# A change to a kernel

A Trainium2 kernel in Tile. Each change is traced through the code before it is run; then its result is given, and at the end why.

## The reference

~~~python
import jax, jax.numpy as jnp
from jax import lax
import numpy as np
D_MODEL = 2048
BATCH = 1
SEQ = 512
DEPTH = 1
CTX_LEN = 256
GRID_W = 64
N_HEADS = 8
N_KV_HEADS = 2
HEAD_DIM = 128
GROUP = N_HEADS // N_KV_HEADS
ATTN_WIDTH = N_HEADS * HEAD_DIM
KV_WIDTH = N_KV_HEADS * HEAD_DIM
CONV_WIDTH = D_MODEL - ATTN_WIDTH
CONV_GROUPS = 16
CONV_K = 3
IN_WIDTH = ATTN_WIDTH + 2 * KV_WIDTH + 3 * CONV_WIDTH
D_FF = 5632
ROPE_THETA = 10000.0
ROPE_AXIS_DIM = HEAD_DIM // 2
Q_BLOCK = 128
EPS = 1e-6
N_MOD = 6
kernel_name = "hybrid_gqa_shortconv_convffn_dit"
def rmsnorm(x, w):
    xf = x.astype(jnp.float32)
    y = xf * lax.rsqrt(jnp.mean(xf * xf, axis=-1, keepdims=True) + EPS)
    return (y * w.astype(jnp.float32)).astype(x.dtype)
def modulate(h, shift, scale):
    return h * (1.0 + scale[:, None, :]) + shift[:, None, :]
def dwconv3(x, w):
    xp = jnp.pad(x, ((0, 0), (1, 1), (0, 0)))
    return xp[:, :-2] * w[0] + xp[:, 1:-1] * w[1] + xp[:, 2:] * w[2]
def rope_axis(x, pos):
    half = ROPE_AXIS_DIM // 2
    freqs = ROPE_THETA ** (-jnp.arange(half, dtype=jnp.float32) / half)
    ang = pos.astype(jnp.float32)[:, None] * freqs[None, :]
    cos = jnp.cos(ang)[None, :, None, :]
    sin = jnp.sin(ang)[None, :, None, :]
    xf = x.astype(jnp.float32)
    x1, x2 = xf[..., :half], xf[..., half:]
    return jnp.concatenate([x1 * cos - x2 * sin, x2 * cos + x1 * sin], axis=-1)
def rope_2d(x, row, col):
    out = jnp.concatenate([rope_axis(x[..., :ROPE_AXIS_DIM], row),
                           rope_axis(x[..., ROPE_AXIS_DIM:], col)], axis=-1)
    return out.astype(x.dtype)
def split_proj(p):
    o = 0
    q = p[..., o:o + ATTN_WIDTH]; o += ATTN_WIDTH
    k = p[..., o:o + KV_WIDTH]; o += KV_WIDTH
    v = p[..., o:o + KV_WIDTH]; o += KV_WIDTH
    cb = p[..., o:o + CONV_WIDTH]; o += CONV_WIDTH
    cc = p[..., o:o + CONV_WIDTH]; o += CONV_WIDTH
    ch = p[..., o:o + CONV_WIDTH]
    return q, k, v, cb, cc, ch
def heads(t, n_heads):
    b, n = t.shape[:2]
    return t.reshape(b, n, n_heads, HEAD_DIM)
def attend(qb, k, v):
    b, nq = qb.shape[:2]
    qg = qb.reshape(b, nq, N_KV_HEADS, GROUP, HEAD_DIM)
    s = jnp.einsum('bqkgd,bskd->bkgqs', qg, k,
                   preferred_element_type=jnp.float32) * (HEAD_DIM ** -0.5)
    p = jax.nn.softmax(s, axis=-1).astype(v.dtype)
    o = jnp.einsum('bkgqs,bskd->bqkgd', p, v)
    return o.reshape(b, nq, ATTN_WIDTH)
def short_conv(cb, cc, ch, w):
    return cb * dwconv3(cc * ch, w)
def merge_groups(attn, conv, aon, con, w_o):
    return jnp.concatenate([rmsnorm(attn, aon), rmsnorm(conv, con)], axis=-1) @ w_o
def conv_ffn(h, w_up, w_conv, w_down):
    u = dwconv3(h @ w_up, w_conv)
    a, g = u[..., :D_FF], u[..., D_FF:]
    return (jax.nn.silu(g) * a) @ w_down
def setup_inputs(seed: int = 0) -> dict:
    key = jax.random.key(seed)
    ks = jax.random.split(key, 20)
    f32 = jnp.float32
    nrm = lambda k, s, sc: jax.random.normal(k, s, f32) * sc
    return {
        "x": nrm(ks[0], (BATCH, SEQ, D_MODEL), 1.0),
        "c": nrm(ks[1], (BATCH, D_MODEL), 1.0),
        "ctx": nrm(ks[2], (BATCH, CTX_LEN, D_MODEL), 1.0),
        "c_ctx": nrm(ks[3], (D_MODEL,), 1.0),
        "w_ada": nrm(ks[4], (DEPTH, D_MODEL, N_MOD * D_MODEL), 0.5 * D_MODEL ** -0.5),
        "b_ada": nrm(ks[5], (DEPTH, N_MOD * D_MODEL), 0.01),
        "norm1_w": 1.0 + nrm(ks[6], (DEPTH, D_MODEL), 0.02),
        "w_in": nrm(ks[7], (DEPTH, D_MODEL, IN_WIDTH), D_MODEL ** -0.5),
        "q_norm_w": 1.0 + nrm(ks[8], (DEPTH, HEAD_DIM), 0.02),
        "k_norm_w": 1.0 + nrm(ks[9], (DEPTH, HEAD_DIM), 0.02),
        "conv_w": nrm(ks[10], (DEPTH, CONV_K, CONV_WIDTH), CONV_K ** -0.5),
        "attn_out_norm_w": 1.0 + nrm(ks[11], (DEPTH, ATTN_WIDTH), 0.02),
        "conv_out_norm_w": 1.0 + nrm(ks[12], (DEPTH, CONV_WIDTH), 0.02),
        "w_o": nrm(ks[13], (DEPTH, D_MODEL, D_MODEL), D_MODEL ** -0.5),
        "norm2_w": 1.0 + nrm(ks[14], (DEPTH, D_MODEL), 0.02),
        "w_ffn_up": nrm(ks[15], (DEPTH, D_MODEL, 2 * D_FF), D_MODEL ** -0.5),
        "ffn_conv_w": nrm(ks[16], (DEPTH, CONV_K, 2 * D_FF), CONV_K ** -0.5),
        "w_ffn_down": nrm(ks[17], (DEPTH, D_FF, D_MODEL), D_FF ** -0.5),
        "final_norm_w": 1.0 + nrm(ks[18], (D_MODEL,), 0.02),
    }
def reference(x, c, ctx, c_ctx, w_ada, b_ada, norm1_w, w_in, q_norm_w, k_norm_w,
              conv_w, attn_out_norm_w, conv_out_norm_w, w_o, norm2_w,
              w_ffn_up, ffn_conv_w, w_ffn_down, final_norm_w):
    b, n, _ = x.shape
    rows = n // GRID_W
    row = jnp.repeat(jnp.arange(rows, dtype=jnp.int32), GRID_W)
    col = jnp.tile(jnp.arange(GRID_W, dtype=jnp.int32), rows)
    nb = n // Q_BLOCK
    xs, cs = x, ctx
    for i in range(DEPTH):
        last = i == DEPTH - 1
        mod = jax.nn.silu(c) @ w_ada[i] + b_ada[i]
        mod_c = jax.nn.silu(c_ctx)[None, :] @ w_ada[i] + b_ada[i]
        sh1, sc1, g1, sh2, sc2, g2 = jnp.split(mod, N_MOD, axis=-1)
        csh1, csc1, cg1, csh2, csc2, cg2 = jnp.split(mod_c, N_MOD, axis=-1)
        h = modulate(rmsnorm(xs, norm1_w[i]), sh1, sc1)
        hc = modulate(rmsnorm(cs, norm1_w[i]), csh1, csc1)
        q, k, v, cb, cc, ch = split_proj(h @ w_in[i])
        qc, kc, vc, cbc, ccc, chc = split_proj(hc @ w_in[i])
        q = rope_2d(rmsnorm(heads(q, N_HEADS), q_norm_w[i]), row, col)
        k = rope_2d(rmsnorm(heads(k, N_KV_HEADS), k_norm_w[i]), row, col)
        v = heads(v, N_KV_HEADS)
        kc = rmsnorm(heads(kc, N_KV_HEADS), k_norm_w[i])
        vc = heads(vc, N_KV_HEADS)
        k_all = jnp.concatenate([kc, k], axis=1)
        v_all = jnp.concatenate([vc, v], axis=1)
        q_blocks = q.reshape(b, nb, Q_BLOCK, N_HEADS, HEAD_DIM).swapaxes(0, 1)
        attn = lax.map(lambda qb: attend(qb, k_all, v_all), q_blocks)
        attn = attn.swapaxes(0, 1).reshape(b, n, ATTN_WIDTH)
        conv = short_conv(cb, cc, ch, conv_w[i])
        xs = xs + g1[:, None, :] * merge_groups(attn, conv, attn_out_norm_w[i],
                                                  conv_out_norm_w[i], w_o[i])
        if not last:
            qc = rmsnorm(heads(qc, N_HEADS), q_norm_w[i])
            attn_c = attend(qc, kc, vc)
            conv_c = short_conv(cbc, ccc, chc, conv_w[i])
            cs = cs + cg1[:, None, :] * merge_groups(attn_c, conv_c, attn_out_norm_w[i],
                                                       conv_out_norm_w[i], w_o[i])
        h2 = modulate(rmsnorm(xs, norm2_w[i]), sh2, sc2)
        xs = xs + g2[:, None, :] * conv_ffn(h2, w_ffn_up[i], ffn_conv_w[i], w_ffn_down[i])
        if not last:
            hc2 = modulate(rmsnorm(cs, norm2_w[i]), csh2, csc2)
            cs = cs + cg2[:, None, :] * conv_ffn(hc2, w_ffn_up[i], ffn_conv_w[i], w_ffn_down[i])
    return rmsnorm(xs, final_norm_w)
_drawn_inputs = setup_inputs
def setup_inputs(seed=0):
    import zlib
    import numpy as np
    out = dict(_drawn_inputs(seed))
    spreads = {}
    factors = {'b_ada': 3.565,
     'norm1_w': 7.475,
     'q_norm_w': 8.0,
     'k_norm_w': 8.0,
     'attn_out_norm_w': 8.0,
     'conv_out_norm_w': 8.0,
     'norm2_w': 8.0,
     'final_norm_w': 2.844}
    for name, (base, spread) in spreads.items():
        noise = np.random.default_rng([zlib.crc32(name.encode()), seed]).standard_normal(out[name].shape)
        drawn = base * np.exp(spread * noise) if base else spread * noise
        out[name] = __import__('jax').numpy.asarray(drawn.astype(out[name].dtype))
    for name, factor in factors.items():
        out[name] = (out[name] * factor).astype(out[name].dtype)
    return out
~~~

## The kernel

This version passes the check below. Parts that the changes do not touch are left out, as marked.

~~~python
import math
from contextlib import ExitStack
import numpy as np
import concourse.bass as bass
import concourse.tile as tile
from concourse import mybir
from concourse._compat import with_exitstack
F32 = mybir.dt.float32
F32R = mybir.dt.float32r
AF = mybir.ActivationFunctionType
ALU = mybir.AluOpType
MUL, ADD, SUB, POW = ALU.mult, ALU.add, ALU.subtract, ALU.pow
P = 128
D = 2048
KT = D // P
T = 512
NT = T // P
C = 256
S = T + C
H = 8
HKV = 2
GRID_W = 64
DFF = 5632
FT = DFF // P
CH = 4
EPS = 1e-6
# ... lines 27 to 41 left out
def tile_hybrid_block(ctx: ExitStack, tc: tile.TileContext, a: dict, out: bass.AP):
    nc = tc.nc
    pe, act, dve, pool, sp = nc.tensor, nc.scalar, nc.vector, nc.gpsimd, nc.sync
    PS = bass.MemoryType.PSUM
    cp = ctx.enter_context(tc.tile_pool(name="cp", bufs=1))
    sm = ctx.enter_context(tc.tile_pool(name="sm", bufs=4))
    wp = ctx.enter_context(tc.tile_pool(name="wp", bufs=3))
    hx = ctx.enter_context(tc.tile_pool(name="hx", bufs=40))
    tp = ctx.enter_context(tc.tile_pool(name="tp", bufs=7))
    dp = ctx.enter_context(tc.tile_pool(name="dp", bufs=1, space=bass.MemoryType.DRAM))
    def big(name):
        return hx.tile([P, T], F32, tag="hx", name=name)
# ... lines 54 to 62 stand in the diff
    ones = cp.tile([P, P], F32, name="ones")
    dve.memset(ones, 1.0)
    half = cp.tile([P, 8], F32, name="half")
    dve.memset(half, -0.5)
    sel = cp.tile([P, H, H], F32, name="sel")
    dve.memset(sel, 0.0)
    for h in range(H):
        dve.memset(sel[:, h, h:h + 1], 1.0)
    mod = cp.tile([P, 96], F32, name="mod")
    modc = cp.tile([P, 32], F32, name="modc")
    sil = cp.tile([P, D], F32, name="sil")
    rstd_c = cp.tile([P, T], F32, name="rstd_c")
    junk = cp.tile([P, 2 * T], F32, name="junk")
    accs = junk[:, T:]
    kraw = [junk[:, :T], cp.tile([P, T], F32, name="kraw1")]
    cacc, rcx = rstd_c[:, :C], rstd_c[:, C:]
    acca, rstd_a = kraw
# ... lines 80 to 85 stand in the diff
        wl = wp.tile([P, 1024], F32, tag="wl", name="wl")
        act.copy(r(wh[:, :n]), wr[:, :n])
# ... lines 88 to 100 stand in the diff
        return split_w(wr, n, eng)
    def mm3(ps, wh, wl, xh, xl, start, stop):
# ... lines 103 to 141 stand in the diff
        v = sm.tile([P, 16], F32, tag="rv", name="rv")[:, :n]
        dve.tensor_scalar(out=v, in0=src, scalar1=1.0 / width, scalar2=EPS, op0=MUL, op1=ADD)
        q = sm.tile([P, 16], F32, tag="rq", name="rq")[:, :n]
        for i in range(0, n, 8):
            e = min(i + 8, n)
            pool.tensor_tensor(out=q[:, i:e], in0=v[:, i:e], in1=half[:, :e - i], op=POW)
# ... lines 148 to 154 left out
    def spread(q, nt, psb):
        pe.matmul(psb, ones, diag(q, nt), start=True, stop=True)
    def rstd_sums(acc, nt, width, ps):
        for t in range(nt):
            pe.matmul(ps[:, 2 * t:2 * t + 2], acc[:, t * P:(t + 1) * P], ones[:, :2],
                      start=True, stop=True)
        return rstd_cols(ps[:, 0:2 * nt:2], nt, width)
    def rstd_spread(q, nt, ps, dst):
        spread(q, nt, ps[:, :nt * P])
        act.copy(dst, ps[:, :nt * P])
    def shift_split(t, bias, hi, lo):
        act.activation(r(hi), t, AF.Identity, bias=bias)
        dve.scalar_tensor_tensor(out=r(lo), in0=t, scalar=bias, in1=hi, op0=ADD, op1=SUB)
    def conv3(dst, src, w, w0, w1, w2):
        act.activation(dst, src, AF.Identity, scale=w1)
# ... lines 170 to 174 left out
    def add_square(acc, src, first, n=T, eng=None):
        if first:
            act.activation(acc, src, AF.Square)
        else:
            s = tmp("sq", n)
            act.activation(s, src, AF.Square)
            (eng or pool).tensor_tensor(out=acc, in0=acc, in1=s, op=ADD)
    arx = ctx.enter_context(ExitStack())
    arp = arx.enter_context(tc.tile_pool(name="arp", bufs=3, side="right"))
    def ar_tile():
        return arp.tile([P, 1024], F32, tag="ar", name="ar")
    def wr_tile():
        return wp.tile([P, 1024], F32, tag="wr", name="wr", bufs=4)
    psx = ctx.enter_context(ExitStack())
# ... lines 189 to 257 stand in the diff
            pool.tensor_tensor(out=qraw[i], in0=qraw[i], in1=rx, op=MUL)
# ... lines 259 to 270 stand in the diff
    ab = ctx.enter_context(ExitStack())
    kvp = ab.enter_context(tc.tile_pool(name="kvp", bufs=1, reuse_waits="tile"))
    cs = kvp.tile([P, T], F32, name="cs")
    sn = kvp.tile([P, T], F32, name="sn")
    Kh = [kvp.tile([P, S], F32, name=f"Kh{i}") for i in range(HKV)]
# ... lines 276 to 278 left out
    qs = kvp.tile([P, NT, H], F32, name="qs")
    qsn = kvp.tile([P, NT, H], F32, name="qsn")
    qb = kvp.tile([P, H], F32, name="qb")
    rest = list(range(32, 48)) + list(range(64, 80)) + list(range(48, 64))
    def ada2(n, tile_, eng=None):
# ... lines 284 to 290 stand in the diff
        for hf in range(2):
            wh, wl = load_w(a["w_in"][m, :, hf * 1024:(hf + 1) * 1024], 1024, eng)
            for kk in range(8):
                k = hf * 8 + kk
                sl = slice(kk * P, (kk + 1) * P)
                mm3(ps, wh[:, sl], wl[:, sl], hh[k], hl[k], k == 0, k == KT - 1)
                if parts and k in parts:
                    parts[k]()
        return ps
    def conv_mid(pc, ph):
        c = tmp("cc")
        act.copy(c, pc)
        dve.tensor_tensor(out=c, in0=c, in1=ph, op=MUL)
        return c
    def conv_out(g, c, pb):
# ... lines 306 to 312 stand in the diff
    with tc.tile_pool(name="scp", bufs=1, reuse_waits="tile") as scp:
        qacc = scp.tile([P, 2, H], F32, tag="qacc", name="qacc")
        shb, dgs = {}, {}
        def shift_diag(i):
            dgs[i] = [diag(mod[:, o:o + 4], 4) for o in (8 * i, 8 * i + 4)]
# ... lines 318 to 323 left out
        def shift_dot(i, h):
            wr = ar_tile()
            fetch(wr, a["w_qt"][h, :, 1024 * i:1024 * (i + 1)])
            dve.tensor_tensor_reduce(out=wr, in0=wr, in1=shb[i], op0=MUL, op1=ADD, scale=1.0,
                                     scalar=0.0, accum_out=qacc[:, i, h:h + 1])
        def ctx_stat(k):
            x = tmp("cx")
# ... lines 331 to 337 stand in the diff
            sp.dma_start(out=cs, in_=a["cos"])
            sp.dma_start(out=sn, in_=a["sin"])
            act.activation(cs, cs, AF.Identity, scale=w)
            act.activation(sn, sn, AF.Identity, scale=w)
        def rope(src, dst, eng):
            t2 = tmp("r2")
# ... lines 344 to 349 left out
        def head_sums(sqs, n):
# ... lines 351 to 354 left out
            rows = tmp("rows", n)
            act.copy(rows[:nh], ps[:nh, :n])
            return rows
        def head_cols(rows, nh, n):
            pt = psum("ht")
# ... lines 360 to 365 left out
        def mm3_half(ps, i, wh, wl, xh, xl, k):
            o = half_bank(ps, i)
            first, last = k == 0 and i == 0, k == KT - 1 and i == 1
# ... lines 369 to 390 left out
        def ctx_h(k2):
            x = tmp("cx")
            x2 = x.rearrange("p (a n) -> p a n", a=2)
            sp.dma_start(out=x2, in_=a["ctx"][:, 2 * k2:2 * k2 + 2])
            hi, lo = tmp("chi"), tmp("clo")
            for kk in range(2):
                k = k2 * 2 + kk
                dve.scalar_tensor_tensor(out=x2[:, kk], in0=x2[:, kk],
                                         scalar=modc[:, 16 + k:17 + k], in1=rcx, op0=MUL, op1=MUL)
                shift_split(x2[:, kk], modc[:, k:k + 1], half_bank(hi, kk), half_bank(lo, kk))
            hcs[k2] = (hi, lo) + load_w(a["w_kv"][k2], 1024)
        def ctx_kv(k2):
            if k2 == 0:
                v_["ck"], v_["cv"] = psum("ck"), psum("cv")
            pck, pcv = v_["ck"], v_["cv"]
            hi2, lo2, wh, wl = hcs.pop(k2)
            for kk in range(2):
                k = k2 * 2 + kk
                hi, lo = half_bank(hi2, kk), half_bank(lo2, kk)
                for i in range(HKV):
                    sl = slice(kk * 512 + i * P, kk * 512 + (i + 1) * P)
                    mm3_half(pck, i, wh[:, sl], wl[:, sl], hi, lo, k)
                sl = slice(kk * 512 + 256, kk * 512 + 512)
                for t in range(C // P):
                    ts = slice(t * P, (t + 1) * P)
                    mm3_half(pcv, t, hi[:, ts], lo[:, ts], wh[:, sl], wl[:, sl], k)
# ... lines 417 to 468 left out
        def q_b(h):
            if h == 0:
                v_["hr"] = psum("qr")
            pe.matmul(v_["hr"][:H, :], sel[:, h, :], qsq[h], start=h == 0, stop=h == H - 1)
        QE = (pool, dve)
        stats = [lambda k=k: ctx_stat(k) for k in range(KT // 2)]
# ... lines 475 to 488 stand in the diff
                        lst.pop(0)()
            ada2(min(na, 2), ar_tile)
            ada2(na - 2, ar_tile, pool)
        def q_bias():
            dve.tensor_tensor(out=qb[:, :NQ], in0=qacc[:, 0, :NQ], in1=qacc[:, 1, :NQ], op=ADD)
        acts = {}
        def at(s, f):
            acts.setdefault(s, []).append(f)
# ... lines 497 to 507 left out
        TIMES = (0,3,7,4,9)
# ... lines 509 to 511 left out
        at(1, lambda: shift_row(0))
        at(TIMES[1] - 1, lambda: shift_diag(1))
        at(TIMES[1], lambda: shift_row(1))
        at(TIMES[2], q_bias)
        at(1, k_a)
        at(2, k_b)
# ... lines 518 to 529 stand in the diff
            at(s, lambda h=h: q_b(h))
        kst = []
        for i in range(HKV):
            act.copy(kraw[i], g0[i])
            s = tmp("ksq")
            act.activation(s, g0[i], AF.Square)
# ... lines 536 to 538 left out
        ps, c = [], None
        for s in range(16):
            m = 7 if s == 0 else (20, 28, 12)[(s - 1) % 3] + 2 + (s - 1) // 3
            p_ = project(m, psum("pj"), eng=pool if s < 8 or s % 2 else None)
# ... lines 543 to 559 left out
    with tc.tile_pool(name="psS", bufs=2, space=PS, reuse_waits="tile") as psS, \
            tc.tile_pool(name="psB", bufs=1, space=PS, reuse_waits="tile") as psB, \
            tc.tile_pool(name="pp", bufs=4, reuse_waits="tile") as pp:
        def psum(name, bufs=1):
            return psB.tile([P, T], F32, tag=name, name=name, bufs=bufs)
        ah, al = [], []
        units = [(h, pr) for h in range(H) for pr in range(2)]
        qhl, probs, pts = {}, {}, {}
        def split_q(h):
            qh, ql = tmp("qh"), tmp("ql")
            act.copy(r(qh), qraw[h])
            pool.tensor_tensor(out=r(ql), in0=qraw[h], in1=qh, op=SUB)
            qhl[h] = (qh, ql)
        def scores(u):
# ... lines 574 to 577 left out
            for tt in range(2):
                t = pr * 2 + tt
                ts = slice(t * P, (t + 1) * P)
                sc = psS.tile([P, 2 * T], F32, tag="sc", name="sc")
                for o, n in ((0, T), (T, C)):
                    sl = slice(o, o + n)
                    pe.matmul(sc[:, sl], r(qh[:, ts]), r(Kh[kv][:, sl]), start=True, stop=False)
                    pe.matmul(sc[:, sl], r(qh[:, ts]), r(Kl[kv][:, sl]), start=False, stop=False)
                    pe.matmul(sc[:, sl], r(ql[:, ts]), r(Kh[kv][:, sl]), start=False, stop=True)
                st = sm.tile([P, 4], F32, tag="st4", name="st4", bufs=8)
                dve.reduce_max(out=st[:, 0:1], in_=sc[:, :S], axis=mybir.AxisListType.X)
                dve.tensor_tensor(out=st[:, 1:2], in0=st[:, 0:1], in1=qsn[:, t, h:h + 1], op=MUL)
                p_ = pp.tile([P, S], F32, tag="p", name="p")
# ... lines 591 to 600 stand in the diff
            pt = psum("pt", 2)
            for kk in range(2):
                for tt in range(2):
                    k = k2 * 2 + kk
                    pe.transpose(pt[:, kk * 256 + tt * P:kk * 256 + (tt + 1) * P],
                                 Pn[tt][:, k * P:(k + 1) * P], ident)
            ph, pl = big("ph"), big("pl")
            act.copy(r(ph), pt)
            dve.tensor_tensor(out=r(pl), in0=pt, in1=ph, op=SUB)
            pts[u, k2] = (ph, pl)
        po_ = {}
        def values(u, k2):
            h, pr = units[u]
            kv = h // (H // HKV)
            if k2 == 0:
                po_[u] = psum("po")[:, :256]
            po = po_[u]
            ph, pl = pts.pop((u, k2))
            for kk in range(2):
                k = k2 * 2 + kk
                vs = slice(kv * P, (kv + 1) * P)
                mm3(po, Vh[:, k, vs], Vl[:, k, vs], ph[:, kk * 256:(kk + 1) * 256],
                    pl[:, kk * 256:(kk + 1) * 256], k == 0, k == S // P - 1)
            if k2 < 2:
                return
            if pr == 0:
                ah.append(big("ah"))
# ... lines 628 to 652 stand in the diff
        for t in range(NT):
            pe.transpose(pt[:, t * H:(t + 1) * H], qrow[:H, t * P:(t + 1) * P], ident[:H, :H])
        for t in range(NT):
# ... lines 656 to 722 stand in the diff
    def psum(name):
        return psD.tile([P, T], F32, tag="ps", name=name)
# ... lines 725 to 738 stand in the diff
                                 op0=MUL, op1=MUL)
        dve.tensor_tensor(out=x, in0=ps, in1=x, op=ADD)
        add_square(accs, x, m == 0, eng=dve if m > 12 else pool)
        xs.append(x)
        ada2(1, wr_tile)
        if m < 4:
            hi = fp.tile([P, T], F32, tag="hid", name="fh")
            lo = fp.tile([P, T], F32, tag="hid", name="fl")
        else:
            hi, lo = big("hh"), big("hl")
        sc = mod[:, 64 + m:65 + m]
        act.activation(r(hi), x, AF.Identity, scale=sc)
# ... lines 751 to 756 stand in the diff
        conv3(ua, pa, T, col("ffn_conv_w", i), col("ffn_conv_w", 88 + i),
              col("ffn_conv_w", 176 + i))
        conv3(ug, pg, T, col("ffn_conv_w", 44 + i), col("ffn_conv_w", 132 + i),
              col("ffn_conv_w", 220 + i))
        act.activation(ug, ug, AF.Silu)
# ... lines 762 to 782 left out
    rows = {}
# ... lines 784 to 789 left out
    def bias_dot(i, n):
        wr = wr_tile()
# ... lines 792 to 796 left out
    st = None
    for k in range(KT):
        wh, wl = load_w(a["w_u0"][k], 6 * P, pool)
        for i in range(6):
            sl = slice(i * P, (i + 1) * P)
            mm3(g0[i], wh[:, sl], wl[:, sl], hh[k], hl[k], k == 0, k == KT - 1)
        if k == 0:
            st = psum("st")
# ... lines 805 to 817 left out
    hh, hl = [f[0] for f in fin], [f[1] for f in fin]
# ... lines 819 to 821 left out
        for p_ in (i, 3 + i):
# ... lines 823 to 828 left out
    def up(m):
        ps = psum("up")
        for hf in range(2):
            wh, wl = load_w(a["w_up"][m, :, hf * 1024:(hf + 1) * 1024], 1024)
            for kk in range(8):
                k = hf * 8 + kk
# ... lines 835 to 841 stand in the diff
            for mm in range(2):
                m = m2 * 2 + mm
                ps = psum("dn")[:, :n]
                for kk in range(CH):
                    sl = slice((mm * CH + kk) * P, (mm * CH + kk + 1) * P)
                    hi, lo = hid[c * CH + kk]
                    mm3(ps, wh[:, sl], wl[:, sl], hi[:, ts], lo[:, ts], kk == 0, kk == CH - 1)
# ... lines 849 to 856 stand in the diff
        pg = up(FT + i)
        hid.append(gate(i, pa, pg))
# ... lines 859 to 885 stand in the diff
def _layout(inputs):
    i = {k: np.asarray(v) for k, v in inputs.items()}
    d = {}
    d["x"] = i["x"][0].T.reshape(KT, P, T).transpose(1, 0, 2)
    d["ctx"] = i["ctx"][0].T.reshape(KT, P, C).transpose(1, 0, 2)
# ... lines 891 to 893 left out
    w_in = i["w_in"][0]
# ... lines 895 to 908 left out
    cs = []
# ... lines 910 to 916 left out
    hf = P // 4
# ... lines 918 to 941 left out
~~~

## The check

Each version is built for the chip and then run in the instruction-level simulator with its race detector on. The run must end, and the outputs must be finite and agree with the reference within bounds. A version can fail by a data race, a semaphore race, a deadlock, NaN or inf, wrong values, a read of memory that it has not written, or a refusal by the build. The simulator fills memory that was never written with NaN and refuses most reads of bytes that still belong to an earlier tile. Tile gives a tile its slot at its first write; tiles of one tag take their slots in the order in which the code first writes them, while other ready work may be reordered; a deadlock over slots is found when the kernel is built.

## Change 1, to the kernel above

~~~diff
--- before.py
+++ after.py
@@ -54,9 +54,7 @@
     def tmp(name, n=T):
         return tp.tile([P, T], F32, tag="t", name=name)[:, :n]
     cols = cp.tile([P, NCOL], F32, name="cols")
-    sp.dma_start(out=cols, in_=a["cols"])
     ident = cp.tile([P, P], F32, name="ident")
-    sp.dma_start(out=ident, in_=a["ident"])
     def col(name, i):
         o = COFF[name] + i
         return cols[:, o:o + 1]
@@ -80,6 +78,7 @@
     xp = dp.tile([P, KT, T], F32, name="xp")
     yd = dp.tile([P, 8, T], F32, name="yd")
     warm = sm.tile([P, 8], F32, tag="warm", name="warm", bufs=1)
+    act.activation(warm, ones[:, :8], AF.Silu)
     pool.tensor_tensor(out=warm, in0=ones[:, :8], in1=half, op=POW)
     def split_w(wr, n, eng=None):
         wh = wp.tile([P, 1024], F32, tag="wh", name="wh")
@@ -88,13 +87,21 @@
         (eng or dve).tensor_tensor(out=r(wl[:, :n]), in0=wr[:, :n], in1=wh[:, :n], op=SUB)
         return wh, wl
     behind = [None]
-    def fetch_w(dst, src):
-        behind[0] = sp.dma_start(out=dst, in_=src).ins.name
-    def fetch(dst, src):
-        i = sp.dma_start(out=dst, in_=src).ins
+    strict = [True]
+    def pace(i):
         if behind[0] is not None:
             tc.add_manual_dep(i, behind[0], mybir.DependencyInfo(
                 mybir.DependencyClass.NoSync, mybir.DependencyReason.DATA), reason="pace")
+    def fetch_w(dst, src):
+        i = sp.dma_start(out=dst, in_=src).ins
+        if strict[0]:
+            pace(i)
+        behind[0] = i.name
+    def fetch(dst, src):
+        i = sp.dma_start(out=dst, in_=src).ins
+        pace(i)
+        if strict[0]:
+            behind[0] = i.name
     def load_w(src, n, eng=None):
         wr = wp.tile([P, 1024], F32, tag="wr", name="wr", bufs=4)
         fetch_w(wr[:, :n], src)
@@ -103,39 +110,41 @@
         pe.matmul(ps, r(wh), r(xh), start=start, stop=False)
         pe.matmul(ps, r(wh), r(xl), start=False, stop=False)
         pe.matmul(ps, r(wl), r(xh), start=False, stop=stop)
-    def matvec(src, s, dst, tile_, eng=None, add=None):
-        acc = sm.tile([P, 2], F32, tag="acc", name="acc")
-        for i in range(2):
+    late = []
+    def row_dots(j, tile_, w, fn):
+        n = D // w
+        for i in range(n):
             wr = tile_()
-            fetch(wr, src[:, 1024 * i:1024 * (i + 1)])
-            si = s[:, i * 1024:(i + 1) * 1024]
-            if eng is None:
-                dve.tensor_tensor_reduce(out=wr, in0=wr, in1=si, op0=MUL, op1=ADD,
-                                         scale=1.0, scalar=0.0, accum_out=acc[:, i:i + 1])
-            else:
-                eng.tensor_tensor(out=wr, in0=wr, in1=si, op=MUL)
-                act.activation(wr, wr, AF.Identity, accum_out=acc[:, i:i + 1])
-        if add is None:
-            dve.tensor_tensor(out=dst, in0=acc[:, 0:1], in1=acc[:, 1:2], op=ADD)
+            fetch(wr, a["w_ada"][j, :, w * i:w * (i + 1)])
+            if i == 0:
+                while late:
+                    late.pop(0)()
+            fn(wr, slice(i * w, (i + 1) * w), i, i == n - 1)
+    def chain_dot(dst, j, s, acc):
+        def fn(wr, si, i, last):
+            dve.tensor_tensor_reduce(out=wr, in0=wr, in1=s[:, si], op0=MUL, op1=ADD, scale=1.0,
+                                     scalar=acc[:, i - 1:i] if i else col("b_ada", j),
+                                     accum_out=dst[:, j:j + 1] if last else acc[:, i:i + 1])
+        return fn
+    def part_dot(s, acc, eng):
+        def fn(wr, si, i, last):
+            eng.tensor_tensor(out=wr, in0=wr, in1=s[:, si], op=MUL)
+            act.activation(wr, wr, AF.Identity, accum_out=acc[:, i:i + 1])
+        return fn
+    def part_sum(dst, j, acc, n):
+        o = dst[:, j:j + 1]
+        dve.scalar_tensor_tensor(out=o, in0=acc[:, 0:1], scalar=acc[:, 1:2],
+                                 in1=col("b_ada", j), op0=ADD, op1=ADD)
+        if n == 4:
+            dve.scalar_tensor_tensor(out=o, in0=acc[:, 2:3], scalar=acc[:, 3:4], in1=o,
+                                     op0=ADD, op1=ADD)
+    def ada(j, s, dst, tile_, eng=None, w=1024):
+        acc = sm.tile([P, 4], F32, tag="acc", name="acc")
+        if eng is None:
+            row_dots(j, tile_, w, chain_dot(dst, j, s, acc))
         else:
-            dve.scalar_tensor_tensor(out=dst, in0=acc[:, 0:1], scalar=acc[:, 1:2], in1=add,
-                                     op0=ADD, op1=ADD)
-    def ada(j, s, dst, tile_, eng=None):
-        matvec(a["w_ada"][j], s, dst, tile_, eng, col("b_ada", j))
-    def ada_pair(j, tile_):
-        acc = sm.tile([P, 4], F32, tag="acc4", name="acc4")
-        for i in range(2):
-            wr = tile_()
-            fetch(wr, a["w_ada"][j, :, 1024 * i:1024 * (i + 1)])
-            si = slice(i * 1024, (i + 1) * 1024)
-            dve.tensor_tensor_reduce(out=junk, in0=wr, in1=sil[:, si], op0=MUL, op1=ADD,
-                                     scale=1.0, scalar=0.0, accum_out=acc[:, i:i + 1])
-            pool.tensor_tensor(out=wr, in0=wr, in1=silc[:, si], op=MUL)
-            act.activation(wr, wr, AF.Identity, accum_out=acc[:, 2 + i:3 + i])
-        for o, dst in ((0, mod), (2, modc)):
-            dve.scalar_tensor_tensor(out=dst[:, j:j + 1], in0=acc[:, o:o + 1],
-                                     scalar=acc[:, o + 1:o + 2], in1=col("b_ada", j),
-                                     op0=ADD, op1=ADD)
+            row_dots(j, tile_, w, part_dot(s, acc, eng))
+            part_sum(dst, j, acc, D // w)
     def scale1(dst, w):
         dve.tensor_scalar(out=dst, in0=dst, scalar1=1.0, scalar2=w, op0=ADD, op1=MUL)
     def rstd_cols(src, n, width):
@@ -189,69 +198,75 @@
     psA = psx.enter_context(tc.tile_pool(name="psA", bufs=8, space=PS, reuse_waits="tile"))
     def psum(name):
         return psA.tile([P, T], F32, tag="ps", name=name)
-    def load_silu(dst, src):
-        rows = [wr_tile() for _ in range(2)]
-        for i in range(2):
-            sp.dma_start(out=rows[i][0:1, :],
-                         in_=src[i * 1024:(i + 1) * 1024].rearrange("(o k) -> o k", o=1))
-        for j in range(4):
-            ps = psum("cb")
-            pe.matmul(ps, ones[0:1, :], rows[j // 2][0:1, (j % 2) * T:(j % 2 + 1) * T],
-                      start=True, stop=True)
-            act.activation(dst[:, j * T:(j + 1) * T], ps, AF.Silu)
     order = ctx.enter_context(ExitStack())
     order.enter_context(tc.manual_schedule(engines={mybir.EngineType.PE}))
     hh = [big(f"hh{k}") for k in range(KT)]
     hl = [big(f"hl{k}") for k in range(KT)]
     qraw = [None] * H
     NQ = 7
-    joined = set(range(1,32,2))
     slx = ctx.enter_context(ExitStack())
     slp = slx.enter_context(tc.tile_pool(name="slp", bufs=1, side="right"))
     silc = slp.tile([P, D], F32, name="silc")
     with tc.tile_pool(name="xpl", bufs=16) as xpl:
-        load_silu(sil, a["c"])
+        rows = [wr_tile() for _ in range(2)]
+        for i in range(2):
+            sp.dma_start(out=rows[i][0:1, :],
+                         in_=a["c_ctx"][i * 1024:(i + 1) * 1024].rearrange("(o k) -> o k", o=1))
+        for i in range(2):
+            h = slice(i * 1024, (i + 1) * 1024)
+            sp.dma_start(out=sil[:, h],
+                         in_=a["c"][h].rearrange("(o k) -> o k", o=1).broadcast_to([P, 1024]))
+            act.activation(sil[:, h], sil[:, h], AF.Silu)
+        for j in range(4):
+            ps = psum("cb")
+            pe.matmul(ps, ones[0:1, :], rows[j // 2][0:1, (j % 2) * T:(j % 2 + 1) * T],
+                      start=True, stop=True)
+            act.activation(silc[:, j * T:(j + 1) * T], ps, AF.Silu)
         xt = []
         acc, rx = kraw[1], rstd_c
-        def mod1(j):
-            if j in joined:
-                ada_pair(j, ar_tile)
-            else:
-                ada(j, sil, mod[:, j:j + 1], ar_tile)
+        def mod1(j, *src):
+            ada(j, sil, mod, src[0], None, *src[1:])
         def load_x(k):
             if k < KT:
                 x = xpl.tile([P, T], F32, tag="x", name="x")
                 fetch(x, a["x"][:, k])
                 xt.append(x)
         g0 = [psum(f"g0_{i}") for i in range(NQ)]
-        load_x(0)
-        load_x(1)
-        add_square(acc, xt[0], True)
-        sq = 1
+        late += [lambda: sp.dma_start(out=cols, in_=a["cols"])]
+        sq = 0
+        NAQ = 12
+        def g0src(k):
+            return (lambda: big('aq'), 512) if k < NAQ else (ar_tile,)
+        XK, SK, PK = ({0:2,8:2,9:2,10:2},12,(14,5))
         for k in range(KT):
             sc = mod[:, 16 + k:17 + k]
-            mod1(16 + k)
+            if not k:
+                mod1(16, *g0src(0))
+                load_x(0)
+                sp.dma_start(out=ident, in_=a["ident"])
+                ws = load_w(a["w_g0"][0], NQ * P, dve)
             scale1(sc, col("norm1_w", k))
             x = xt[k]
             act.activation(r(hh[k]), x, AF.Identity, scale=sc)
             dve.scalar_tensor_tensor(out=r(hl[k]), in0=x, scalar=sc, in1=hh[k], op0=MUL, op1=SUB)
-            wh, wl = load_w(a["w_g0"][k], NQ * P, pool)
-            for _ in range(2 if k in (1, 2, 3, 4, 5) else 1):
+            wh, wl = ws
+            if k + 1 < KT:
+                ws = load_w(a["w_g0"][k + 1], NQ * P, pool)
+                mod1(17 + k, *g0src(k + 1))
+            for _ in range(XK.get(k, 1)):
                 load_x(len(xt))
             while sq < len(xt) - 1 or sq < KT and len(xt) == KT:
-                add_square(acc, xt[sq], False, eng=dve)
+                add_square(acc, xt[sq], sq == 0, eng=dve)
                 sq += 1
             for i in range(NQ):
                 sl = slice(i * P, (i + 1) * P)
                 mm3(g0[i], wh[:, sl], wl[:, sl], hh[k], hl[k], k == 0, k == KT - 1)
-                if k == KT - 3 and i == 3:
+                if (k, i) == PK:
                     rstd_spread(q, NT, st, rx)
-            if k == 0:
-                load_silu(silc, a["c_ctx"])
-            if k == KT - 6:
+            if k == SK:
                 st = psum("st")
                 q = rstd_sums(acc, NT, D, st)
-        mod1(0)
+        mod1(0, ar_tile)
         for i in range(NQ):
             qraw[i] = big(f"q{i}")
             act.copy(qraw[i], g0[i])
@@ -259,12 +274,14 @@
         g0 = [psum(f"g1_{i}") for i in range(8)]
         for k in range(KT):
             if k + 1 < KT:
-                mod1(k + 1)
+                mod1(k + 1, ar_tile)
             t = tmp("hm")
             dve.scalar_tensor_tensor(out=t, in0=xt[k], scalar=mod[:, 16 + k:17 + k], in1=rx,
                                      op0=MUL, op1=MUL)
             shift_split(t, mod[:, k:k + 1], hh[k], hl[k])
             wh, wl = load_w(a["w_g1"][k], 8 * P, pool)
+            if k == 0:
+                strict[0] = False
             for i in range(8):
                 sl = slice(i * P, (i + 1) * P)
                 mm3(g0[i], wh[:, sl], wl[:, sl], hh[k], hl[k], k == 0, k == KT - 1)
@@ -284,7 +301,7 @@
         for _ in range(n):
             if rest:
                 j = rest.pop(0)
-                ada(j, sil, mod[:, j:j + 1], tile_, eng)
+                ada(j, sil, mod, tile_, eng)
                 if j >= 64:
                     scale1(mod[:, j:j + 1], col("norm2_w", j - 64))
     def project(m, ps, parts=None, eng=None):
@@ -306,7 +323,7 @@
         u = tmp("cu")
         conv3(u, c, T, col("conv_w", g), col("conv_w", 8 + g), col("conv_w", 16 + g))
         dve.tensor_tensor(out=u, in0=u, in1=pb, op=MUL)
-        add_square(accs, u, g == 0)
+        add_square(accs, u, g == 0, eng=dve if g == 7 else pool)
         if g < 7:
             sp.dma_start(out=yd[:, g], in_=u)
         return u
@@ -331,7 +348,7 @@
             sp.dma_start(out=x.rearrange("p (a n) -> p a n", a=2), in_=a["ctx"][:, 2 * k:2 * k + 2])
             add_square(rstd_c, x, k == 0)
         def ada_c(j):
-            ada(j, silc, modc[:, j:j + 1], ar_tile)
+            ada(j, silc, modc, ar_tile)
             if j >= 16:
                 scale1(modc[:, j:j + 1], col("norm1_w", j - 16))
         def tables(w):
@@ -475,14 +492,13 @@
         cq = []
         for k in range(KT):
             for j in (16 + k, k):
-                if j not in joined:
-                    cq.append(lambda j=j: ada_c(j))
-                elif j >= 16:
-                    scale1(modc[:, j:j + 1], col("norm1_w", j - 16))
+                cq.append(lambda j=j: ada_c(j))
+        CN = 10
         dots = [lambda i=i, h=h: shift_dot(i, h) for i in range(2) for h in range(NQ)]
-        plan = [(4,0,2,0),(4,0,2,0),(0,3,2,0),(0,4,1,0),(0,2,1,0),(0,2,1,0),(0,2,1,0),(0,1,2,0),(0,0,2,0),(0,0,2,0)]+[(0,0,0,2)]*6
+        plan = [(4,0,0),(4,0,0),(0,3,0),(0,4,0),(0,2,0),(0,2,0),(0,2,0),(0,1,0),(0,0,0),(0,0,0)]+[(0,0,2)]*6
         def slot_fill(s):
-            ns, nd, nc_, na = plan[s]
+            ns, nd, na = plan[s]
+            nc_ = -(-len(cq) // (CN - s)) if s < CN else 0
             for lst, n in ((stats, ns), (dots, nd), (cq, nc_)):
                 for _ in range(n):
                     if lst:
@@ -518,12 +534,12 @@
         at(4, k_c)
         at(2, stat_a)
         at(3, stat_b)
-        CS = TIMES[3]
-        for k2 in range(KT // 2):
-            at(CS + k2, lambda k2=k2: ctx_kv(k2))
-            at(CS + k2 - 1, lambda k2=k2: ctx_h(k2))
+        CSL = [5,6,7,8,9,10,11,12]
+        for k2, sl in enumerate(CSL):
+            at(sl, lambda k2=k2: ctx_kv(k2))
+            at(sl - 1, lambda k2=k2: ctx_h(k2))
         for i, f in enumerate((ctx_a, ctx_b, ctx_c, ctx_d)):
-            at(CS + 7 + i, f)
+            at(CSL[-1] + i, f)
         for h in range(H):
             s = min(TIMES[4] + h, 15)
             at(s - 1, lambda h=h: q_a(h))
@@ -591,10 +607,7 @@
                 act.activation(p_, sc[:, :S], AF.Exp, bias=st[:, 1:2], scale=qs[:, t, h:h + 1],
                                accum_out=st[:, 2:3])
                 dve.reciprocal(st[:, 3:4], st[:, 2:3])
-                if tt:
-                    act.activation(p_, p_, AF.Identity, scale=st[:, 3:4])
-                else:
-                    dve.tensor_scalar(out=p_, in0=p_, scalar1=st[:, 3:4], scalar2=None, op0=MUL)
+                dve.tensor_scalar(out=p_, in0=p_, scalar1=st[:, 3:4], scalar2=None, op0=MUL)
                 probs[u].append(p_)
         def transposed(u, k2):
             Pn = probs[u]
@@ -628,25 +641,25 @@
                 al.append(big("al"))
             hi, lo = ah[h], al[h]
             ts = slice(pr * 256, (pr + 1) * 256)
-            add_square(acca[:, ts], po, h == 0, 256)
+            add_square(acca[:, ts], po, h == 0, 256, eng=dve if u > 13 else pool)
             act.activation(r(hi[:, ts]), po, AF.Identity, scale=col("attn_out_norm_w", h))
             dve.scalar_tensor_tensor(out=r(lo[:, ts]), in0=po, scalar=col("attn_out_norm_w", h),
                                      in1=hi[:, ts], op0=MUL, op1=SUB)
         ch_, cl_, oc_ = [], [], {}
         def conv_half(m, part):
             if part == 0:
-                oc_[m] = (psum("pt", 2) if m == KT - 2 else psum("oc"),) + load_w(a["w_o"][m, :, 1024:], 1024, pool)
+                oc_[m] = (psum("pt", 2) if m == KT - 1 else psum("oc"),) + load_w(a["w_o"][m, :, 1024:], 1024, pool)
             ps, wh, wl = oc_[m]
-            for k in ((0, 1, 2), (3, 4, 5), (6, 7))[part]:
+            for k in (2 * part, 2 * part + 1):
                 sl = slice(k * P, (k + 1) * P)
                 mm3(ps, wh[:, sl], wl[:, sl], ch_[k], cl_[k], k == 0, k == 7)
-            if part < 2:
+            if part < 3:
                 return
-            xr = (cs, sn)[m % 2]
+            xr, t = (cs, sn)[m % 2], tmp("co")
             sp.dma_start(out=xr, in_=a["x"][:, m])
-            dve.scalar_tensor_tensor(out=ps, in0=ps, scalar=mod[:, 32 + m:33 + m], in1=rstd_c,
+            dve.scalar_tensor_tensor(out=t, in0=ps, scalar=mod[:, 32 + m:33 + m], in1=rstd_c,
                                      op0=MUL, op1=MUL)
-            dve.tensor_tensor(out=xr, in0=ps, in1=xr, op=ADD)
+            pool.tensor_tensor(out=xr, in0=t, in1=xr, op=ADD)
             sp.dma_start(out=xp[:, m], in_=xr)
         split_q(0)
         pt = psum("pt", 2)
@@ -656,67 +669,90 @@
             q = rstd_cols(pt[:, t * H:(t + 1) * H], H, P)
             dve.tensor_scalar(out=qs[:, t, :], in0=q, scalar1=P ** -0.5, scalar2=None, op0=MUL)
             dve.tensor_scalar(out=qsn[:, t, :], in0=q, scalar1=-(P ** -0.5), scalar2=None, op0=MUL)
-        pc = project(27, psum("pt", 2), {8: lambda: scores(0)})
         ys = []
         for g in range(0, 8, 2):
             yt = ar_tile()
             n = 2 if g < 6 else 1
             sp.dma_start(out=yt[:, :n * T].rearrange("p (a n) -> p a n", a=n), in_=yd[:, g:g + n])
             ys += [yt[:, :T], yt[:, T:]]
-        split_q(1)
-        ph = project(35, psum("po"), {6: lambda: scores(1)})
-        c = conv_mid(pc, ph)
-        pb = project(19, psum("oc"), {
-            3: lambda: transposed(0, 0),
-            5: lambda: transposed(0, 1),
-            6: lambda: values(0, 0),
-            7: lambda: transposed(0, 2),
-            8: lambda: values(0, 1),
-            9: lambda: scores(2),
-            10: lambda: values(0, 2),
-            11: lambda: transposed(1, 0),
-            13: lambda: transposed(1, 1),
-            14: lambda: values(1, 0),
-            15: lambda: transposed(1, 2)})
-        ys[7] = conv_out(7, c, pb)
-        values(1, 1)
-        for g in range(8):
+        def conv_prep(g):
             hi, lo = big("ch"), big("cl")
             act.activation(r(hi), ys[g], AF.Identity, scale=col("conv_out_norm_w", g))
             dve.scalar_tensor_tensor(out=r(lo), in0=ys[g], scalar=col("conv_out_norm_w", g),
                                      in1=hi, op0=MUL, op1=SUB)
             ch_.append(hi)
             cl_.append(lo)
-        for u in range(2, len(units)):
-            ada2(1, ar_tile)
+        pc = project(27, psum("pt", 2))
+        split_q(1)
+        ph = project(35, psum("po"), {6: lambda: scores(0)})
+        c = conv_mid(pc, ph)
+        pb = psum("oc")
+        def gate_conv(part):
+            hf = part // 4
+            if part % 4 == 0:
+                oc_["b"] = load_w(a["w_in"][19, :, hf * 1024:(hf + 1) * 1024], 1024)
+            wh, wl = oc_["b"]
+            for k in (2 * part, 2 * part + 1):
+                sl = slice(k % 8 * P, (k % 8 + 1) * P)
+                mm3(pb, wh[:, sl], wl[:, sl], hh[k], hl[k], k == 0, k == KT - 1)
+            if part < 7:
+                conv_prep(part)
+            else:
+                ys[7] = conv_out(7, c, pb)
+                conv_prep(7)
+        def conv_sums():
+            oc_["q"] = rstd_sums(accs, NT, 1024, psum("pt", 2))
+        def conv_spread():
+            rstd_spread(oc_["q"], NT, psum("pt", 2), rstd_c)
+        fill = [lambda i=i: gate_conv(i) for i in range(8)]
+        fill += [lambda m=m, i=i: conv_half(m, i) for m in range(KT) for i in range(4)]
+        def step():
+            fill.pop(0)()
+        step()
+        step()
+        step()
+        nu = len(units)
+        hooks = {(1,3): conv_sums, (2,0): conv_spread}
+        extra = [()]*2+[(0,),(0,1)]*7
+        def hook(u, i):
+            if (u, i) in hooks:
+                hooks[u, i]()
+        for u in range(nu):
             transposed(u, 0)
-            if u == 2:
-                values(1, 2)
-            if u + 1 < len(units):
+            hook(u, 0)
+            step()
+            if u:
+                values(u - 1, 2)
+            hook(u, 1)
+            if u + 1 < nu:
                 scores(u + 1)
-            if u % 2 == 0 and units[u][0] + 1 < H:
-                split_q(units[u][0] + 1)
+            hook(u, 2)
+            step()
+            hook(u, 3)
             transposed(u, 1)
             values(u, 0)
-            if u == 2:
-                q = rstd_sums(accs, NT, 1024, psum("pt", 2))
-            conv_half(u - 2, 0)
+            hook(u, 4)
+            step()
+            hook(u, 5)
             transposed(u, 2)
+            step()
+            hook(u, 6)
             values(u, 1)
-            conv_half(u - 2, 1)
-            values(u, 2)
-            if u == 2:
-                rstd_spread(q, NT, psum("pt", 2), rstd_c)
-            conv_half(u - 2, 2)
-            if u % 2:
-                ada2(1, ar_tile, pool)
-        for m in range(KT - 2, KT):
-            for part in range(3):
-                conv_half(m, part)
+            hook(u, 7)
+            if u % 2 == 1 and units[u][0] + 2 < H:
+                split_q(units[u][0] + 2)
+            for e in extra[u]:
+                ada2(1, ar_tile, (None, pool)[e])
+        step()
+        values(nu - 1, 2)
+        step()
+        step()
+        step()
         st = psum("po")
         qa = rstd_sums(acca, NT, 1024, st)
         qat = sm.tile([P, 4], F32, tag="qat", name="qat", bufs=1)
         dve.tensor_copy(qat, qa)
+        step()
     ab.close()
     arx.close()
     psD = ctx.enter_context(tc.tile_pool(name="psD", bufs=8, space=PS, reuse_waits="tile"))
@@ -725,14 +761,7 @@
     xsp = ctx.enter_context(tc.tile_pool(name="xsp", bufs=16, reuse_waits="tile"))
     fp = ctx.enter_context(tc.tile_pool(name="fp", bufs=8, reuse_waits="tile"))
     xs, hh, hl = [], [], []
-    for m in range(KT):
-        ps = psum("oa")
-        wh, wl = load_w(a["w_o"][m, :, :1024], 1024, pool)
-        for k in range(8):
-            sl = slice(k * P, (k + 1) * P)
-            mm3(ps, wh[:, sl], wl[:, sl], ah[k], al[k], k == 0, k == 7)
-        if m == 0:
-            rstd_spread(qat, NT, psum("st"), rstd_a)
+    def merge(m, ps):
         x = xsp.tile([P, T], F32, tag="xs", name="xs")
         sp.dma_start(out=x, in_=xp[:, m])
         dve.scalar_tensor_tensor(out=ps, in0=ps, scalar=mod[:, 32 + m:33 + m], in1=rstd_a,
@@ -751,6 +780,19 @@
         dve.scalar_tensor_tensor(out=r(lo), in0=x, scalar=sc, in1=hi, op0=MUL, op1=SUB)
         hh.append(hi)
         hl.append(lo)
+    prev = None
+    for m in range(KT):
+        ps = psum("oa")
+        wh, wl = load_w(a["w_o"][m, :, :1024], 1024, pool)
+        for k in range(8):
+            sl = slice(k * P, (k + 1) * P)
+            mm3(ps, wh[:, sl], wl[:, sl], ah[k], al[k], k == 0, k == 7)
+        if m == 1:
+            rstd_spread(qat, NT, psum("st"), rstd_a)
+        if m:
+            merge(m - 1, prev)
+        prev = ps
+    merge(KT - 1, prev)
     ada2(100, wr_tile)
     def gate(i, pa, pg):
         ua, ug = tmp("ua"), tmp("ug")
@@ -835,7 +877,8 @@
                 sl = slice(kk * P, (kk + 1) * P)
                 mm3(ps, wh[:, sl], wl[:, sl], hh[k], hl[k], k == 0, k == KT - 1)
         return ps
-    def down(c, ts=slice(0, T), last=False):
+    tail = []
+    def down(c, ts=slice(0, T), last=False, hooks={}):
         n = ts.stop - ts.start
         for m2 in range(KT // 2):
             wh, wl = load_w(a["w_dn"][c, :, m2 * 1024:(m2 + 1) * 1024], 1024)
@@ -849,8 +892,17 @@
                 x = xs[m][:, ts]
                 dve.scalar_tensor_tensor(out=x, in0=ps, scalar=mod[:, 80 + m:81 + m],
                                          in1=x, op0=MUL, op1=ADD)
-                if last:
-                    add_square(accs[:, ts], x, m == 0, n, eng=dve if m > 12 else pool)
+                if not last:
+                    continue
+                if m < KT - 2:
+                    add_square(accs[:, ts], x, m == 0, n, eng=dve if m > 11 else pool)
+                else:
+                    tail.append(tmp("sq", n))
+                    act.activation(tail[-1], x, AF.Square)
+                if on_pool(m):
+                    act.activation(x, x, AF.Identity, scale=col("final_norm_w", m))
+            for f in hooks.get(m2, ()):
+                f()
     g2 = [80 + j for j in range(16)]
     for i in range(3, FT):
         pa = up(i)
@@ -859,27 +911,50 @@
         for _ in range(4):
             if g2:
                 j = g2.pop(0)
-                ada(j, sil, mod[:, j:j + 1], wr_tile)
+                ada(j, sil, mod, wr_tile)
         if i % CH == 2 and i > CH:
             down(i // CH - 1)
-    rf = rstd_c
-    for hf in range(2):
-        ts = slice(hf * 256, (hf + 1) * 256)
-        down(FT // CH - 1, ts, True)
-        st = psum("st")
-        rstd_spread(rstd_sums(accs[:, ts], 2, D, st), 2, st, rf[:, ts])
+    fin_ = {}
+    def on_pool(m):
+        return m // 2 in (1, 4, 6)
+    def final_sums(i):
+        parts = [accs[:, i * 256:(i + 1) * 256]] + tail[2 * i:2 * i + 2]
+        st = [psum("st") for _ in range(2)]
+        v = sm.tile([P, 2], F32, tag="fv", name="fv")
+        for n, p_ in enumerate(parts):
+            for t in range(2):
+                pe.matmul(st[t][:, :2], p_[:, t * P:(t + 1) * P], ones[:, :2],
+                          start=n == 0, stop=n == len(parts) - 1)
+        for t in range(2):
+            dve.tensor_scalar(out=v[:, t:t + 1], in0=st[t][:, :1], scalar1=1.0 / D, scalar2=EPS,
+                              op0=MUL, op1=ADD)
+        fin_[i] = sm.tile([P, 2], F32, tag="fq", name="fq")
+        pool.tensor_tensor(out=fin_[i], in0=v, in1=half[:, :2], op=POW)
+    def final_spread(i):
+        fin_[i] = psum("rf")[:, :256], rstd_c[:, i * 256:(i + 1) * 256], fin_[i]
+        ps, rf, q = fin_[i]
+        spread(q, 2, ps)
+        act.copy(rf, ps)
+    def final_out(i):
+        ts = slice(i * 256, (i + 1) * 256)
+        ps, rf, _ = fin_[i]
         for m2 in range(KT // 2):
             t = tmp("of").rearrange("p (a n) -> p a n", a=2)
             for mm in range(2):
                 m = m2 * 2 + mm
                 x = xs[m][:, ts]
-                if m2 % 3 == 2:
-                    act.activation(x, x, AF.Identity, scale=col("final_norm_w", m))
-                    pool.tensor_tensor(out=t[:, mm], in0=x, in1=rf[:, ts], op=MUL)
+                if on_pool(m):
+                    pool.tensor_tensor(out=t[:, mm], in0=x, in1=rf, op=MUL)
                 else:
                     dve.scalar_tensor_tensor(out=t[:, mm], in0=x, scalar=col("final_norm_w", m),
-                                             in1=rf[:, ts], op0=MUL, op1=MUL)
+                                             in1=ps, op0=MUL, op1=MUL)
             sp.dma_start(out=out[:, 2 * m2:2 * m2 + 2, ts], in_=t)
+    down(FT // CH - 1, slice(0, 256), True)
+    down(FT // CH - 1, slice(256, 512), True,
+         {1: [lambda: final_sums(0)], 3: [lambda: final_spread(0), lambda: final_out(0)]})
+    final_sums(1)
+    final_spread(1)
+    final_out(1)
 def _pk(w, m_tiles):
     k, m = w.shape
     return w.reshape(k // P, P, m_tiles, m // m_tiles).transpose(2, 1, 0, 3)
~~~

### Trace

1. Hunks in order.
   - The `cols` and `ident` loads move later, and `warm` gains a Silu on ACT.
   - `pace` and `strict` chain the DMAs. `matvec` and `ada_pair` become `row_dots`, `chain_dot` and `part_dot` (tag `acc` is now [P,4]; `acc4` and the `junk` use are gone).
   - Phase one loads `sil` by a broadcast DMA, takes `aq` tiles from tag `hx`, and loads weights one k ahead.
   - The modc rows all go through `cq`, and ctx slots become 5..12.
   - In attention, the gate projection and conv halves become `fill` steps with hooks.
   - `merge` is delayed by one m. The final norm, already done by halves, is split into `final_sums`, `final_spread` and `final_out` (`tail`, `fv`, `fq`, `rf`).

2. Are `cols` and `ident` written before they are read? `late` holds the `cols` load. `row_dots` pops it at i == 0, ahead of `fn`, and `col("b_ada", j)` is evaluated inside `fn`. The first `row_dots` is `mod1(16, ...)` at k = 0, and `scale1` follows it. `ident` is loaded at k = 0. Its printed readers are the later transposes, and `diag`, if it reads it, first runs at k = 14. Both writes come first.

3. `chain_dot` with w = 512: n = 4. Trip 0 is seeded by `b_ada` and accumulates into acc[0]. Trip 1 takes acc[0] into acc[1], and trip 2 takes acc[1] into acc[2]. Trip 3 takes acc[2] into `dst[:, j]`. With w = 1024, trip 0 writes acc[0] and trip 1 writes dst. Each column is written before it is read, and Tile supplies the same-engine wait that the Trainium skill demands for a [P,1] scalar just produced on VectorE. The operand `scalar=` was 0.0 and is now a [P,1] AP. The skill says VectorE takes such scalars, but not whether this builder call does; this stays a small risk. `part_sum` gives acc0+acc1+b, and for n = 4 also acc2+acc3.

4. Can `aq` tiles starve tag `hx` (40 slots)? Twelve rows of four make 48 transient tiles. At k = 10, hh/hl hold 22 and row 11 takes 4. All `aq` tiles are freed once VectorE has read them. Later 32 plus 7 `qraw` make 39. First writes follow code order, and each `aq` release depends only on earlier work, so no cycle forms.

5. x loads: one at k = 0, then 2, giving 3. Trips 1 to 7 bring it to 10, k = 8 to 12, k = 9 to 14 and k = 10 to 16. `xt[k]` exists at each k. At k = 0 `sq` runs 0 and 1, with `first` true at 0. At k = 10 it reaches 16. `rstd_sums` stands at k = 12, after the last square, and `rstd_spread` at (14, 5) uses its `q`. PSUM: the four `cb` tiles are freed by ACT, then 7 `g0` plus `st` make 8.

6. Can the chain deadlock? Under `strict`, every fetch follows the previous one in program order. A fetch waiting on a `wr` slot waits on a split three loads earlier, whose `wh` slot waits on earlier matmuls, whose operands come from earlier fetches. `ws` holds two of three `wh`/`wl` pairs. Everything points backward.

7. `cq` holds 32 entries. The counts are 4,4,3,3,3,3,3,3,3,3, which sum to 32 by s = 9. `ctx_h(k2)` at slot 4+k2 needs 4(k2+1) entries: 4 at s = 4 (14 done before it), 20 at s = 8 (26 done), 32 at s = 11 (32 done). `ctx_d` lands at slot 15, the last one run. Lines 543-559, which order fill and acts and close `slx`, are left out; the counts hold either way, and `silc` is last needed by s = 9, as before. The bodies of `ctx_a` to `ctx_d` are left out too.

8. Attention fill count: 8 gate parts + 64 conv parts = 72. Steps: 3 + 16×4 + 5 = 72, so no pop meets an empty list. u = 0 runs gate parts 3 to 6. u = 1 runs gate 7, then conv_half(0,0), (0,1), (0,2). u = 2 first runs (0,3).
   - `accs` gets group 7 in gate 7; `conv_sums` at hook (1,3) is later.
   - `conv_spread` at hook (2,0) stands before the step that runs conv_half(0,3), the first reader of the new `rstd_c`.
   - `ch_[7]` is appended in gate 7, after `ys[7] = conv_out(7, c, pb)` replaces the unwritten half tile.

9. `ys` takes four tiles of tag `ar` with 3 buffers. The fourth load waits for tile 0, freed by conv_prep(1) in gate part 1, which needs only tile 0. Part 6 is the first to need tile 3. The loads are unpaced and `strict` is off, so other DMAs need not stand behind them.

10. `hx` in attention: after two split_q, 32 + 6 = 38. Gate part p frees 4 and takes 2. After three parts 32 are live, then `ph`/`pl` pairs are added. Late, ah/al 16 + ch/cl 16 + three pairs 6 = 38, under 40. Tag `t` (7): two heads' qh/ql 4, `c`, `cu`, with `c` freed before `sq`: at most 6. `conv3`'s hidden lines are not shown.

11. PSUM there: psS 4 banks, pt 2, po 1, oc 1. `pb` holds oc until `conv_out`'s multiply; conv_half(0,0) comes after it. m = 15 takes pt while m = 14 drains oc. values(u-1,2) precedes values(u,0), so `po` is released in order. `pp`: units u and u+1 fill 4, and u's are freed by transposed(u,2) before scores(u+2). scores(2h) runs at u = 2h-1, while split_q(h) ran at 2h-3.

12. `extra` makes 7 + 14 = 21 `ada2` calls, the same as 14 + 7 before. With 12 from the slots, 33 rows are done, so mod 64..79 stand before `merge`, and 44..47 arrive by u = 4. `merge(0)` runs at m = 1 after `rstd_spread` writes `rstd_a`; the last is merged after the loop. hh/hl there: 24 + ah/al 16 = 40, exact.

13. Final part. `on_pool` is defined before the first `last=True` call, and the non-last path hits `continue` first. `tail` holds entries 0,1 after half 0 and 2,3 after half 1, so the slice `2*i:2*i+2` is right. accs covers m < 14 and tail 14,15: sixteen squares. The square reads x before the in-place scaling for m in 2,3,8,9,12,13, and `final_out` omits the weight exactly there. GpSimd reads `rf` in SBUF; VectorE reads `ps` with x in SBUF, one PSUM tensor input, as the Trainium skill's PSUM page allows. The two `st` groups sit in separate banks, so their starts do not clear each other. Same-bank readers (ACT copy, VectorE) are serialised by Tile.

14. The broadcast of `c` repeats a source only, which the Trainium skill's DMA page permits. `rows` is rebound later, after its use; `hh`, `hl` and `c` are rebound, if at all, after the last step.

15. Weighing: no certain fault was found. The riskiest new access is `rstd_c` read by conv_half(0,3), closed by `hooks = {(1,3): conv_sums, (2,0): conv_spread}` preceding that step. Residual doubts are the AP `scalar` in `tensor_tensor_reduce` (build refusal) and slot pressure in left-out lines (deadlock). The forecast is a pass.

Verdict before the run: it passes the check (chance of passing: 77 in 100).

### Result

The version passed the check.

## Why change 1 passed

A near version gave wrong values:

~~~text
output 0 (1, 512, 2048): relative error 1.391e+00 (under 2e-2 is asked for); farthest at (0, 104, 96): 107.58645629882812 for -6.5088067054748535
~~~

From that version to this one:

~~~diff
--- before.py
+++ after.py
@@ -121,8 +121,7 @@
                     late.pop(0)()
             fn(wr, slice(i * w, (i + 1) * w), i, i == n - 1)
-    def chain_dot(dst, j, s, acc, out=None):
+    def chain_dot(dst, j, s, acc):
         def fn(wr, si, i, last):
-            dve.tensor_tensor_reduce(out=wr if out is None else out[:, :wr.shape[-1]],
-                                     in0=wr, in1=s[:, si], op0=MUL, op1=ADD, scale=1.0,
+            dve.tensor_tensor_reduce(out=wr, in0=wr, in1=s[:, si], op0=MUL, op1=ADD, scale=1.0,
                                      scalar=acc[:, i - 1:i] if i else col("b_ada", j),
                                      accum_out=dst[:, j:j + 1] if last else acc[:, i:i + 1])
@@ -147,10 +146,4 @@
             row_dots(j, tile_, w, part_dot(s, acc, eng))
             part_sum(dst, j, acc, D // w)
-    def ada_pair(j, tile_, w=1024):
-        acc = sm.tile([P, 8], F32, tag="acc8", name="acc8")
-        f = chain_dot(mod, j, sil, acc, junk)
-        g = part_dot(silc, acc[:, 4:], pool)
-        row_dots(j, tile_, w, lambda *x: (f(*x), g(*x)))
-        part_sum(modc, j, acc[:, 4:], D // w)
     def scale1(dst, w):
         dve.tensor_scalar(out=dst, in0=dst, scalar1=1.0, scalar2=w, op0=ADD, op1=MUL)
@@ -212,5 +205,4 @@
     qraw = [None] * H
     NQ = 7
-    joined = set(range(0))
     slx = ctx.enter_context(ExitStack())
     slp = slx.enter_context(tc.tile_pool(name="slp", bufs=1, side="right"))
@@ -234,8 +226,5 @@
         acc, rx = kraw[1], rstd_c
         def mod1(j, *src):
-            if j in joined:
-                ada_pair(j, *src)
-            else:
-                ada(j, sil, mod, src[0], None, *src[1:])
+            ada(j, sil, mod, src[0], None, *src[1:])
         def load_x(k):
             if k < KT:
@@ -504,8 +493,5 @@
         for k in range(KT):
             for j in (16 + k, k):
-                if j not in joined:
-                    cq.append(lambda j=j: ada_c(j))
-                elif j >= 16:
-                    scale1(modc[:, j:j + 1], col("norm1_w", j - 16))
+                cq.append(lambda j=j: ada_c(j))
         CN = 10
         dots = [lambda i=i, h=h: shift_dot(i, h) for i in range(2) for h in range(NQ)]
@@ -727,5 +713,5 @@
         step()
         nu = len(units)
-        hooks = {(1,7): conv_sums, (2,4): conv_spread}
+        hooks = {(1,3): conv_sums, (2,0): conv_spread}
         extra = [()]*2+[(0,),(0,1)]*7
         def hook(u, i):
~~~

The change splits each output tile's conv half into four queued parts, and the last part reads `rstd_c`. The queue fixes when: three `step()` calls run gate parts 0 to 2, u = 0 runs 3 to 6, and u = 1 runs gate 7 and parts 0 to 2 of conv_half(0). The first `step()` of u = 2 is then conv_half(0, 3), which multiplies by `in1=rstd_c`. `hooks = {(1,3): conv_sums, (2,0): conv_spread}` puts the write just ahead, because `hook(u, 0)` stands before that `step()`. `conv_sums` also follows gate 7, which adds the last square to `accs`.

The near version had `{(1,7): conv_sums, (2,4): conv_spread}`. `hook(u, 4)` comes after the first `step()`, so tile m = 0 was scaled by older contents of `rstd_c`, whose halves had served as `cacc` and `rcx`. Tile orders accesses as the code writes them, so the stale read is ordered: no race, finite wrong numbers. The farthest element, channel 96, lies in m = 0, and token 104 lies in the `cacc` half. That this half held sums of squares, making the factor large, is likely; the message names no line. The rule, write in program order before the read, comes from the code.

The trace in hindsight. The forecast was right. Step 8 decided it, and step 15 named the same read and line as the riskiest; the near run confirms that choice. Step 6 is false in "three loads earlier": `wr` has `bufs=4`, so the slot waits on the split four loads earlier. Step 10 is false in "three pairs 6 = 38": the order of `transposed` and `values` leaves at most two `ph`/`pl` pairs pending, so 16 + 16 + 4 = 36. Neither changes its conclusion. The result settles step 3's doubt, that an AP as `scalar` in `tensor_tensor_reduce` might be refused, and step 15's doubt about slots in lines left out. Steps 7 and 10 leaned partly on such lines (`ctx_a` to `ctx_d`, `conv3`). Chip behaviour: not run.

To carry over. When work is cut into a queue of steps with hooks between them, count the pops to find the step that first reads a reused buffer, and check that the hook that rewrites it stands before that step in program order.
